# A change to a kernel

A Trainium2 kernel in raw Bass. Each change is traced through the code before it is run; then its result is given, and at the end why.

## The inputs

From the reference program:

~~~python
D_MODEL = 2048
BATCH = 1
SEQ = 256
DEPTH = 2
CHUNK = 64
N_MIXERS = 2
N_RET_LAYERS = (DEPTH + 1) // 2
N_SSD_LAYERS = DEPTH // 2
RMS_EPS = 1e-6
RET_HEAD_DK = 256
RET_HEADS = D_MODEL // RET_HEAD_DK
RET_QK = RET_HEADS * RET_HEAD_DK
RET_HEAD_DV = 2 * RET_HEAD_DK
RET_V = RET_HEADS * RET_HEAD_DV
RET_IN = 2 * RET_QK + 2 * RET_V
ROPE_BASE = 10000.0
GN_EPS = 1e-5
SSD_EXPAND = 2
SSD_D_INNER = SSD_EXPAND * D_MODEL
SSD_HEADDIM = 64
SSD_HEADS = SSD_D_INNER // SSD_HEADDIM
SSD_GROUPS = 8
SSD_HEADS_PER_GROUP = SSD_HEADS // SSD_GROUPS
SSD_STATE = 128
SSD_CONV_W = 4
SSD_CONV_DIM = SSD_D_INNER + 2 * SSD_GROUPS * SSD_STATE
SSD_IN = SSD_D_INNER + SSD_CONV_DIM + SSD_HEADS
SSD_NORM_GROUPS = SSD_GROUPS
D_FF = 4 * D_MODEL
kernel_name = "hybrid_retention_ssd_sandwich_trunk"
_drawn_inputs = setup_inputs
def setup_inputs(seed: int = 0) -> dict:
    key = jax.random.key(seed)
    ks = jax.random.split(key, 20)
    f32 = jnp.float32
    def nrm(k, shape, scale):
        return jax.random.normal(k, shape, f32) * scale
    def gain(k, shape):
        return 1.0 + 0.05 * jax.random.normal(k, shape, f32)
    x = jax.random.normal(ks[0], (BATCH, SEQ, D_MODEL), f32)
    norm_mix_pre = gain(ks[1], (DEPTH, D_MODEL))
    norm_mix_post = gain(ks[2], (DEPTH, D_MODEL))
    norm_ffn_pre = gain(ks[3], (DEPTH, D_MODEL))
    norm_ffn_post = gain(ks[4], (DEPTH, D_MODEL))
    ret_w_in = nrm(ks[5], (N_RET_LAYERS, D_MODEL, RET_IN), D_MODEL ** -0.5)
    ret_gn_w = gain(ks[6], (N_RET_LAYERS, RET_V))
    ret_w_out = nrm(ks[7], (N_RET_LAYERS, RET_V, D_MODEL), RET_V ** -0.5)
    ssd_w_in = nrm(ks[8], (N_SSD_LAYERS, D_MODEL, SSD_IN), D_MODEL ** -0.5)
    ssd_conv_w = nrm(ks[9], (N_SSD_LAYERS, SSD_CONV_W, SSD_CONV_DIM), SSD_CONV_W ** -0.5)
    ssd_conv_b = nrm(ks[10], (N_SSD_LAYERS, SSD_CONV_DIM), 0.02)
    dt0 = jnp.exp(jax.random.uniform(ks[11], (N_SSD_LAYERS, SSD_HEADS), f32,
                                     math.log(1e-3), math.log(1e-1)))
    ssd_dt_bias = dt0 + jnp.log(-jnp.expm1(-dt0))
    ssd_a_log = jnp.log(jax.random.uniform(ks[12], (N_SSD_LAYERS, SSD_HEADS), f32, 1.0, 16.0))
    ssd_d = gain(ks[13], (N_SSD_LAYERS, SSD_HEADS))
    ssd_norm_w = gain(ks[14], (N_SSD_LAYERS, SSD_D_INNER))
    ssd_w_out = nrm(ks[15], (N_SSD_LAYERS, SSD_D_INNER, D_MODEL), SSD_D_INNER ** -0.5)
    mlp_w_up = nrm(ks[16], (DEPTH, D_MODEL, D_FF), D_MODEL ** -0.5)
    mlp_w_down = nrm(ks[17], (DEPTH, D_FF, D_MODEL), D_FF ** -0.5)
    return {"x": x,
            "norm_mix_pre": norm_mix_pre, "norm_mix_post": norm_mix_post,
            "norm_ffn_pre": norm_ffn_pre, "norm_ffn_post": norm_ffn_post,
            "ret_w_in": ret_w_in, "ret_gn_w": ret_gn_w, "ret_w_out": ret_w_out,
            "ssd_w_in": ssd_w_in, "ssd_conv_w": ssd_conv_w, "ssd_conv_b": ssd_conv_b,
            "ssd_dt_bias": ssd_dt_bias, "ssd_a_log": ssd_a_log, "ssd_d": ssd_d,
            "ssd_norm_w": ssd_norm_w, "ssd_w_out": ssd_w_out,
            "mlp_w_up": mlp_w_up, "mlp_w_down": mlp_w_down}
def setup_inputs(seed=0):
    import zlib
    import numpy as np
    out = dict(_drawn_inputs(seed))
    spreads = {}
    factors = {'ssd_conv_b': 4.194, 'ssd_d': 3.108}
    for name, (base, spread) in spreads.items():
        noise = np.random.default_rng([zlib.crc32(name.encode()), seed]).standard_normal(out[name].shape)
        drawn = base * np.exp(spread * noise) if base else spread * noise
        out[name] = __import__('jax').numpy.asarray(drawn.astype(out[name].dtype))
    for name, factor in factors.items():
        out[name] = (out[name] * factor).astype(out[name].dtype)
    return out
~~~

## The kernel

This version passes the check below. Parts that the changes do not touch are left out, as marked.

~~~python
from contextlib import ExitStack
import numpy as np
import concourse.bass as bass
from concourse import mybir
ALU = mybir.AluOpType
ACT = mybir.ActivationFunctionType
AX_X = mybir.AxisListType.X
F32 = mybir.dt.float32
F32R = mybir.dt.float32r
BF16 = mybir.dt.bfloat16
P = 128
SEQ = 256
T = SEQ // P
D = 2048
KT = D // P
NB = 512
# ... lines 17 to 21 left out
NBANK = 4
DECAY_CHUNK = 64
HEADS = 8
DK = 256
DV = 512
PAIRS = HEADS // 2
INNER = 4096
GROUPS = 8
SHEADS = 64
HPG = SHEADS // GROUPS
HD = 64
TAPS = 4
CONV_KT = 48
FF_GROUPS = 4
RMS_EPS = 1e-6
# ... lines 37 to 50 stand in the diff
        self.full = turns * NBANK + (static + 1)
        self.turn = turns + static // NBANK
        self.static, self.turns = static, turns
    def __add__(self, n):
# ... lines 55 to 60 stand in the diff
    def next(self):
        self.n += 1
        return self.base + self.n
    def loop(self, i, per):
        self.start, self.per = self.base + self.n, per
        self.base, self.n = i * per + self.start, 0
    def end(self, times):
        assert self.n == self.per, (self.n, self.per)
        self.base, self.n = self.start + times * self.per, 0
def hybrid_trunk(nc, x, norm_mix_pre, norm_mix_post, norm_ffn_pre, norm_ffn_post, ret_w_in, ret_gn_w,
                 ret_w_out, ssd_w_in, ssd_conv_w, ssd_conv_b, ssd_dt_bias, ssd_a_log, ssd_d, ssd_norm_w,
                 ssd_w_out, mlp_w_up, mlp_w_down, rot_cos, rot_sin, ret_decay, masks, out):
    with ExitStack() as ctx:
        def sb(name, shape, dt=F32):
            return ctx.enter_context(nc.sbuf_tensor(name, shape, dt))
        def sem(name):
            return ctx.enter_context(nc.semaphore(name))
# ... lines 78 to 85 left out
        cols = sb("cols", [P, NCOLS])
        mask = sb("mask", [P, 3, P])
        ident, upto, after = mask[:, 0, :], mask[:, 1, :], mask[:, 2, :]
# ... lines 89 to 91 left out
        rstd = sb("rstd", [P, 8, T])
# ... lines 93 to 125 left out
        rows = part(10752, 4, P)
        acc = part(0, T, D)
        mw = part(4096, T, D)
        zt = part(8192, 2, 2, NB)
        wpost = part(10240, D)
# ... lines 131 to 154 left out
        gemm = ctx.enter_context(nc.psum_tensor("gemm", [P, 2, T, NB], F32))
        banks = ctx.enter_context(nc.psum_tensor("banks", [P, NBANK, NB], F32))
        raw_full = [sem(f"raw_full{i}") for i in range(RAW)]
        hi_ready, lo_ready, chunk_done = sem("hi_ready"), sem("lo_ready"), sem("chunk_done")
        drained = [sem(f"drained{i}") for i in range(2)]
# ... lines 160 to 169 stand in the diff
        head_rstd_ready, y_scaled = sem("head_rstd_ready"), sem("y_scaled")
        rms_cols_ready, ht_lo_ready = sem("rms_cols_ready"), sem("ht_lo_ready")
        conv_done = sem("conv_done")
        squared, acc_zero, mw_ready = sem("squared"), sem("acc_zero"), sem("mw_ready")
        dtw_hi_ready, dtw_lo_ready = sem("dtw_hi_ready"), sem("dtw_lo_ready")
        dt_abs, dt_exp, a_exp, da_ready = sem("dt_abs"), sem("dt_exp"), sem("a_exp"), sem("da_ready")
        woff_ready, conv_silu, bcg_ready = sem("woff_ready"), sem("conv_silu"), sem("bcg_ready")
        da_masked, m_done, x_ready, gated = sem("da_masked"), sem("m_done"), sem("x_ready"), sem("gated")
# ... lines 178 to 189 stand in the diff
            def load_unit(u, w, kt0, col):
                for c in range(CH):
                    free = u * CH + (c - RAW + 1)
                    if not isinstance(free, int) or free > 0:
                        sp.wait_ge(lo_ready, free)
                    sp.dma_start(w_raw[:, c % RAW, :, :],
                                 w[:, bass.ds(kt0 + CK * c, CK), bass.ds(col, NB)]
                                 ).then_inc(raw_full[c % RAW], 16)
            def load_pair(p):
                u = p * 6 + U_RET
                load_unit(u, w_in_v, 0, p * 512)
                if not isinstance(p, int):
                    f = Fill(F_RET + 3, (p - 1) * 3)
                    sp.wait_ge(consumed[f.bank], f.turn + 1)
# ... lines 204 to 210 left out
            def load_out(u0, w):
                for b in range(4):
                    for half in range(2):
                        load_unit(u0 + 2 * b + half, w, KT * half, NB * b)
            def load_mlp(u0, layer):
                with sp.Fori(0, FF_GROUPS) as g:
                    for j in range(4):
# ... lines 218 to 223 stand in the diff
                             ).then_inc(x_full[i], 16)
            load_pair(0)
            with sp.Fori(1, PAIRS) as p:
# ... lines 227 to 229 left out
            for k, col in enumerate((8192, 8704, 9216, 9728)):
                load_unit(U_SSD + k, w_si_v, 0, col)
            with sp.Fori(1, GROUPS + 1) as g1:
                load_unit(g1 * 2 + (U_SSD + 2), w_si_v, 0, g1 * NB + (INNER - NB))
                load_unit(g1 * 2 + (U_SSD + 3), w_si_v, 0, g1 * NB + (-NB))
# ... lines 235 to 241 stand in the diff
        @block.tensor
        def _(pe):
            def chunk(u, c, hi, lo, kt0, par, start, stop):
# ... lines 245 to 269 left out
            def unit(u, par, turn, hi=ut_hi, lo=ut_lo, kt0=0, start=True, stop=True, turned=False, before={}, after_={}):
                if start and (not isinstance(turn, int) or turn > 0):
                    pe.wait_ge(drained[par], turn * 4)
# ... lines 273 to 283 left out
            def free(f):
                if not isinstance(f.turn, int) or f.turn > 0:
                    pe.wait_ge(consumed[f.bank], f.turn)
            def turn_to_channels(f, src):
                free(f)
                for kk in range(2):
                    for t in range(T):
                        at = SEQ * kk + P * t
                        tr = pe.transpose(banks[:, f.bank, at:at + P], src(t, kk), ident)
                tr.then_inc(bank_full, 1)
            def norm_fill(phase, j):
# ... lines 295 to 310 stand in the diff
            def rms_fill(f, n, src):
                pe.wait_ge(rms_cols_ready, n)
                free(f)
# ... lines 314 to 325 stand in the diff
                    g = f + (2 * hh + mt)
                    free(g)
                    w = SEQ - P * mt
                    for k in range(2):
                        s_ = pe.matmul(banks[:, g.bank, 0:w], kt_[:, hh, k, P * mt:P * (mt + 1)],
                                       qt[:, hh, k, P * mt:SEQ], start=(k == 0), stop=(k == 1))
                    s_.then_inc(bank_full, 1)
            def values(p, fs, f, hh):
                for mt in range(T):
                    g = fs + (2 * hh + mt)
                    pe.wait_ge(consumed[g.bank], g.turn + 1)
                pe.wait_ge(drained[hh], (p * 3 + (B_RET + 1)) * 4 + 4)
                for t in range(T):
# ... lines 339 to 344 left out
                    v_.then_inc(bank_full, 1)
# ... lines 346 to 352 left out
            def pair_rest(p):
# ... lines 354 to 357 left out
                                              5: [lambda: scores(p, pair_fill(p, 0), 1)]})
                unit(u + 4, 0, b + 2)
                unit(u + 5, 1, b + 2, after_={1: [lambda: values(p, pair_fill(p, 0), pair_fill(p, 4), 0)],
# ... lines 361 to 367 stand in the diff
                pair_rest(p)
            def yt_wait(f):
                return [lambda: pe.wait_ge(consumed[f.bank], f.turn + 1)]
            def out_projection(u0, b0, tail0, tail1, waits0, waits1):
# ... lines 372 to 410 left out
            def dt_back():
# ... lines 412 to 415 left out
                for t in range(T):
                    tr = pe.transpose(banks[:, f.bank, SHEADS * t:SHEADS * (t + 1)],
                                      dt_t[0:SHEADS, P * t:P * (t + 1)], ident[0:SHEADS, 0:SHEADS])
                tr.then_inc(bank_full, 1)
            def decay_sums():
# ... lines 421 to 432 left out
            def group_seg(g, f, i):
                pe.wait_ge(da_masked, g * 4 + (i + 1))
                free(f + i)
                pe.matmul(banks[:, (f + i).bank, :], after, mm[:, i, :], start=True, stop=True
                          ).then_inc(bank_full, 1)
            def back_fills(g, f):
                pe.wait_ge(conv_silu, g * 2 + 10)
                for t in range(T):
# ... lines 441 to 444 left out
                    b_.then_inc(bank_full, 1)
            def group_y(g, f):
                pe.wait_ge(x_ready, g * 5 + 3)
                pe.wait_ge(m_done, g * 4 + 4)
                for t in range(T):
# ... lines 450 to 454 left out
                    y_.then_inc(bank_full, 1)
                free(f + 2)
                pe.matmul(banks[:, (f + 2).bank, :], cb[:, 1, :], xoff, start=True, stop=True
                          ).then_inc(bank_full, 1)
            def group_out(g, f):
                pe.wait_ge(group_scaled, g * 2 + 2)
                for i in range(2):
# ... lines 462 to 468 stand in the diff
                4: [lambda: group_cb(0, Fill(F_G0)), lambda: group_seg(0, Fill(F_G0 + 1), 0)],
                5: [lambda: group_seg(0, Fill(F_G0 + 1), 1)],
                6: [lambda: group_seg(0, Fill(F_G0 + 1), 2)],
                7: [lambda: group_seg(0, Fill(F_G0 + 1), 3)]})
            unit(U_SSD + 5, 1, B_SSD + 2, after_={6: [lambda: back_fills(0, Fill(F_G0 + 5))]})
            with pe.Fori(1, GROUPS) as g:
                def gf(idx):
                    return Fill(F_G1 + idx, (g - 1) * 3)
                unit_t(g * 2 + (U_SSD + 4), 0, g + (B_SSD + 2), after_={
                    2: [lambda: group_y(g - 1, gf(0))],
                    4: [lambda: group_cb(g, gf(3)), lambda: group_seg(g, gf(4), 0)],
                    5: [lambda: group_seg(g, gf(4), 1)],
# ... lines 481 to 491 stand in the diff
        @block.scalar
        def _(act):
            def slot(u, c):
# ... lines 495 to 508 left out
            def block_done(u):
                act.wait_ge(chunk_done, u * CH + CH)
            def split_fill(f, dst, k, col, ready):
                act.wait_ge(bank_full, f.full)
                if col is None:
                    act.activation(dst[:, bass.ds(k, 2), :].rearrange("p a b -> p (a b)"), banks[:, f.bank, :], ACT.Copy
                                   ).then_inc(ready, 1)
# ... lines 516 to 519 left out
                s_.then_inc(ready, 1)
            def square(src, t, total, n):
                if not isinstance(n, int) or n >= T:
                    act.wait_ge(squares_done, n - (T - 1))
                act.activation(junk[:, t, :], src, ACT.Square, accum_out=total).then_inc(squares_done, 1)
            def norm_hi(phase, j):
                split_fill(Fill(F_PHASE[phase] + j), ut_hi, 2 * j, COL_PRE[phase] + 2 * j, ut_hi_ready)
            def squares(phase, b):
# ... lines 528 to 534 stand in the diff
            def root(k):
                act.wait_ge(var_ready, k + 1)
                act.activation(std[:, k, :], var[:, k, :], ACT.Sqrt).then_inc(std_ready, 1)
# ... lines 538 to 546 stand in the diff
                for c, fs in more.items():
                    at[c] = list(fs) + at.get(c, [])
                unit(u, at)
            for i, (src, n) in enumerate((
                    (norm_mix_pre.rearrange("l (k c) -> (l k) c", c=P), 32),
                    (norm_ffn_pre.rearrange("l (k c) -> (l k) c", c=P), 32),
                    (ret_gn_w.rearrange("l (k c) -> (l k) c", c=P), 32),
# ... lines 554 to 565 stand in the diff
                act.dma_start(dst, src.to_broadcast([P, SHEADS])
                              ).then_inc(ssdc_full, 16)
            def load_wpost(src, f_or_u):
                act.wait_ge(chunk_done, f_or_u * CH)
# ... lines 570 to 576 stand in the diff
                block_done(u)
                act.wait_ge(rstd_ready, k + 1)
                for t in range(T):
                    act.activation(dst[:, t, :], gemm[:, par, t, :], func, scale=rstd[:, k, t:t + 1]
                                   ).then_inc(drained[par], 2)
# ... lines 582 to 607 left out
            def out_projection(u0, k, post, tail0, tail1):
                for b in range(4):
                    at = dict(tail0) if b == 0 else {0: [lambda b=b: square_block(u0 + 2 * b - 1, (b - 1) % 2, k, b - 1)]}
                    unit(u0 + 2 * b, at)
                    at = dict(tail1) if b == 0 else {}
# ... lines 613 to 617 left out
            def mlp(phase, u0, post):
                def hidden(g, j):
                    block_done(g * 8 + (u0 + j))
                    for i in range(2):
                        act.activation(zt[:, j % 2, i, :], gemm[:, j % 2, i, :], ACT.Relu).then_inc(drained[j % 2], 2)
# ... lines 623 to 627 left out
                def rest(g, last):
                    u = g * 8 + u0
                    for j in range(1, 5):
                        unit(u + j, {0: [lambda j=j: hidden(g, j - 1)], 2: [lambda j=j: hidden_hi(g, j - 1)]})
# ... lines 632 to 639 stand in the diff
                b_last = b0 + 4 * (FF_GROUPS - 1) + 2
                first_unit(phase, u0)
                with act.Fori(0, FF_GROUPS - 1) as g:
                    rest(g, False)
                    unit(g * 8 + (u0 + 8))
# ... lines 645 to 657 left out
            def exp_a():
                act.wait_ge(ssdc_full, 48)
                act.activation(a_bc, a_bc, ACT.Exp).then_inc(a_exp, 1)
            def exp_edges():
                f = Fill(F_DECAY)
                act.wait_ge(bank_full, f.full)
# ... lines 664 to 680 left out
            def group_root(g):
                act.wait_ge(group_var_ready, g + 1)
                act.activation(group_std[:, :], group_var[:, :], ACT.Sqrt).then_inc(group_std_ready, 1)
            def group_hi(g, f):
                for i in range(2):
                    split_fill(f + i, yt_hi, g * 4 + 2 * i, g * 4 + (COL_SN + 2 * i), yt_hi_ready)
# ... lines 687 to 705 left out
            def x_silu(g):
                return {3 + 2 * i: [lambda i=i: conv_out(g * 2 + 8, i, conv[:, 2 * i:2 * i + 2, :])] for i in range(2)}
            unit(U_SSD + 5, merged({0: [lambda: exp_seg(Fill(F_G0 + 1), 3)]}, x_silu(0)))
            with act.Fori(1, GROUPS) as g:
                def gf(idx):
                    return Fill(F_G1 + idx, (g - 1) * 3)
                u = g * 2 + (U_SSD + 4)
                unit(u, {0: [lambda: evacuate_block(u - 1, 1, sz, ACT.Silu, 4)],
                         5: [lambda: exp_seg(gf(4), 0)], 6: [lambda: exp_seg(gf(4), 1)],
# ... lines 715 to 725 stand in the diff
        def _(dve):
            steps = Steps()
            def slot(u, c):
# ... lines 729 to 739 left out
            def block_done(u):
                dve.wait_ge(chunk_done, u * CH + CH)
            def split_fill(f, hi, lo, k, col, ready, n):
                dve.wait_ge(ready, n)
                if col is None:
                    dve.tensor_tensor(lo[:, k:k + 2, :].rearrange("p a b -> p (a b)"), banks[:, f.bank, :],
                                      hi[:, k:k + 2, :].rearrange("p a b -> p (a b)").bitcast(F32),
                                      ALU.subtract).then_inc(consumed[f.bank], 1)
# ... lines 748 to 753 left out
                s_.then_inc(consumed[f.bank], 1)
            def norm_lo(phase, j):
                split_fill(Fill(F_PHASE[phase] + j), ut_hi, ut_lo, 2 * j, COL_PRE[phase] + 2 * j,
                           ut_hi_ready, 8 * phase + j + 1)
            def mean_square(k):
                n = steps.next()
                dve.tensor_reduce(var[:, k, :], ssq[:, k, :, :], AX_X, ALU.add).then_inc(dve_step, 1)
                dve.wait_ge(dve_step, n)
                dve.tensor_scalar(var[:, k, :], var[:, k, :], 1.0 / D, RMS_EPS, ALU.mult, ALU.add
                                  ).then_inc(var_ready, 1)
            def inverse(k):
                dve.wait_ge(std_ready, k + 1)
                dve.reciprocal(rstd[:, k, :], std[:, k, :]).then_inc(rstd_ready, 1)
            def pre_norm(phase):
                dve.wait_ge(squares_done, squares_before(2 * phase) + 8)
                mean_square(2 * phase)
                inverse(2 * phase)
                if phase % 2 == 1:
                    dve.wait_ge(rstd_ready, 2 * phase + 1)
                    n = steps.next()
# ... lines 774 to 809 stand in the diff
                dve.wait_ge(rstd_ready, k + 1)
                dve.tensor_copy(dst, rstd[:, k, :].unsqueeze(2).to_broadcast([P, T, P])).then_inc(rms_cols_ready, 1)
            def scale_tables():
                dve.wait_ge(rot_full, 32)
                f = Fill(F_ROW0)
                dve.wait_ge(bank_full, f.full)
                n = steps.next()
                dve.tensor_tensor(cos_t, cos_t, banks[:, f.bank, 0:SEQ], ALU.mult).then_inc(dve_step, 1)
                dve.tensor_tensor(sin_t, sin_t, banks[:, f.bank, 0:SEQ], ALU.mult).then_inc(consumed[f.bank], 1)
                dve.wait_ge(dve_step, n)
                dve.wait_ge(consumed[f.bank], f.turn + 1)
            def rotate(p, k):
# ... lines 822 to 824 left out
                for hh in range(2):
# ... lines 826 to 829 left out
                    r_.then_inc(drained[k], 2)
# ... lines 831 to 880 left out
            first_unit(0, U_RET)
            pair_rest(0)
            with dve.Fori(1, PAIRS) as p:
                steps.loop(p - 1, 8)
                unit(p * 6 + U_RET, pair_tail(p - 1))
# ... lines 886 to 906 stand in the diff
                    for i in range(2):
                        dve.wait_ge(ht_hi_ready, (g + (phase // 2) * FF_GROUPS) * 8 + (2 * j + i + 1))
                        k = 4 * j + 2 * i
# ... lines 910 to 912 left out
                def add_block(u, d):
                    block_done(u)
                    dve.wait_ge(acc_zero, phase // 2 + 1)
                    for t in range(T):
                        a = acc[:, t, NB * d:NB * (d + 1)]
                        dve.scalar_tensor_tensor(out=a, in0=gemm[:, d % 2, t, :], scalar=inv_ms[:, phase // 2, t:t + 1],
                                                 in1=a, op0=ALU.mult, op1=ALU.add).then_inc(drained[d % 2], 2)
                def rest(g):
                    u = g * 8 + u0
                    for j in range(1, 5):
# ... lines 923 to 936 stand in the diff
                dve.tensor_tensor(yt_lo[:, 28:32, :].rearrange("p a b -> p (a b)"), dt_raw.rearrange("p a b -> p (a b)"),
                                  yt_hi[:, 28:32, :].rearrange("p a b -> p (a b)").bitcast(F32), ALU.subtract
                                  ).then_inc(dtw_lo_ready, 1)
            def chained(make):
                n = steps.next()
                make().then_inc(dve_step, 1)
                dve.wait_ge(dve_step, n)
            def dt_input():
                f = Fill(F_DT_BACK)
                dve.wait_ge(bank_full, f.full)
                dve.wait_ge(rstd_ready, 5)
                dve.wait_ge(ssdc_full, 48)
# ... lines 949 to 951 left out
                s_.then_inc(consumed[f.bank], 1)
                dve.wait_ge(consumed[f.bank], f.turn + 1)
# ... lines 954 to 1055 left out
            def group_lo(g, f):
                for i in range(2):
                    split_fill(f + i, yt_hi, yt_lo, g * 4 + 2 * i, g * 4 + (COL_SN + 2 * i),
                               yt_hi_ready, g * 2 + (16 + i + 1))
# ... lines 1060 to 1083 left out
            with dve.Fori(1, GROUPS) as g:
                steps.loop(g - 1, 13)
                def gf(idx):
                    return Fill(F_G1 + idx, (g - 1) * 3)
                u = g * 2 + (U_SSD + 4)
                unit(u, {3: [lambda: gather_y(g - 1, gf(0))],
                         5: [lambda: mask_cb(gf(3))]})
                unit(u + 1, merged(x_conv(g), {
                    0: [lambda: weigh_scores(gf(4), gf(3), 0),
# ... lines 1093 to 1113 stand in the diff
                    pool.wait_ge(drained[k], (p * 3 + B_RET) * 4 + 2 * (hh + 1))
                    for i in range(2):
                        pool.tensor_tensor(dst[:, hh, i, :], rot_a[:, hh, SEQ * i:SEQ * (i + 1)],
                                           rot_b[:, hh, SEQ * (1 - i):SEQ * (2 - i)], (ALU.subtract, ALU.add)[i]
                                           ).then_inc(rot_done, 1)
            def heads_scale(p):
                pool.wait_ge(head_rstd_ready, p + 1)
                for i in range(4):
                    if i % 2 == 0:
                        f = Fill(F_RET + 4 + i, p * 3)
                        pool.wait_ge(consumed[f.bank], f.turn + 1)
                        f = f + 1
                        pool.wait_ge(consumed[f.bank], f.turn + 1)
                    y = sg[:, i // 2, i % 2, :]
                    pool.tensor_tensor(y, y, head_rstd[:, i:i + 1].to_broadcast([P, NB]), ALU.mult).then_inc(y_scaled, 1)
            with pool.Fori(0, PAIRS) as p:
# ... lines 1130 to 1137 stand in the diff
                        for i in range(2):
                            pool.wait_ge(drained[j % 2], (g * 4 + (b0 + j // 2)) * 4 + 2 * (i + 1))
                            z = zt[:, j % 2, i, :]
                            pool.tensor_tensor(z, z, z, ALU.mult).then_inc(squared, 1)
                pool.wait_ge(wpost_full, 16 * (phase + 1))
                for d in range(4):
                    for t in range(T):
                        pool.wait_ge(drained[d % 2], (b0 + 14 + d // 2) * 4 + 2 * (t + 1))
# ... lines 1146 to 1151 stand in the diff
            def mask_da(g):
                for i in range(4):
                    t, q = i // 2, i % 2
                    pool.tensor_tensor(mm[:, i, :].rearrange("p (a b) -> p a b", a=4),
                                       upto.unsqueeze(1).to_broadcast([P, 4, P]),
                                       da[:, t, bass.ds(g * HPG + 4 * q, 4)].unsqueeze(2).to_broadcast([P, 4, P]),
                                       ALU.mult).then_inc(da_masked, 1)
            def x_products(g, back):
# ... lines 1160 to 1163 left out
                for t in range(T):
                    f = back + t
                    pool.wait_ge(consumed[f.bank], f.turn + 1)
# ... lines 1167 to 1173 left out
            def gate(g, f):
# ... lines 1175 to 1181 left out
                pool.tensor_tensor(yy[:, 1, :], yy[:, 1, :], sz[:, 1, :], ALU.mult).then_inc(gated, 1)
            def group_scale(g):
                pool.wait_ge(group_rstd_ready, g + 1)
                for t in range(T):
                    pool.tensor_tensor(yy[:, t, :], yy[:, t, :], group_rstd[:, t:t + 1].to_broadcast([P, NB]),
                                       ALU.mult).then_inc(group_scaled, 1)
# ... lines 1188 to 1193 left out
            with pool.Fori(1, GROUPS) as g:
                def gf(idx):
                    return Fill(F_G1 + idx, (g - 1) * 3)
# ... lines 1197 to 1199 left out
                pool.wait_ge(bank_full, gf(2).full)
                mask_da(g)
                gate(g - 1, gf(0))
                steps.end(GROUPS - 1)
                group_scale(g - 1)
            x_products(7, Fill(F_GTAIL - 2))
# ... lines 1206 to 1211 stand in the diff
_OUTS = [((1, SEQ, D), "float32")]
def _constants():
    f32 = np.float32
# ... lines 1215 to 1224 left out
    masks = np.stack([i[:, None] == i[None, :], i[:, None] <= i[None, :], i[:, None] > i[None, :]], axis=1)
# ... lines 1226 to 1231 left out
def kernel(**inputs):
# ... lines 1233 to 1239 left out
    for name, a in named:
        arrays[f"in_{name}_dram"] = a
        args.append(nc.dram_tensor(f"in_{name}_dram", a.shape, _mybir.dt.from_np(a.dtype), kind="ExternalInput").ap())
    for i, (shape, dtype) in enumerate(_OUTS):
        dt = _mybir.dt.from_np(_np.dtype(dtype))
        args.append(nc.dram_tensor(f"out_{i}_dram", shape, dt, kind="ExternalOutput").ap())
# ... lines 1246 to 1249 left out
~~~

## The check

Each version is built for the chip and then run in the instruction-level simulator with its race detector on. The run must end, and the outputs must be finite and agree with the reference within bounds. A version can fail by a data race, a semaphore race, a deadlock, NaN or inf, wrong values, a read of memory that it has not written, or a refusal by the build. The simulator fills memory that was never written with NaN and refuses most reads of bytes that still belong to an earlier tile. The race detector takes semaphore waits and drains, with what follows from them, as order. Queue order serves between TensorE's matmuls and transposes, except in the row-tile case below; on another engine it does not order a compute instruction's write after an earlier compute instruction's read, whatever the distance. It also counts as data races, when nothing orders them, two engines on one PSUM bank and 32-partition quadrant, reads included; two matmuls from different row tiles of one tiling mode into one bank and quadrant; and two Pool instructions in which different Q7 cores both read or both write the same 16 partitions, the cores being counted from each operand's start partition. A wait on an engine's compute instruction covers its earlier compute instructions. Most reads of SBUF or PSUM bytes last written under another tensor's name are refused, padding included.

## Change 1, to the kernel above

~~~diff
--- before.py
+++ after.py
@@ -37,14 +37,25 @@
 GN_EPS = 1e-5
 U_RET, U_RET_OUT, U_MLP0, U_SSD, U_SSD_OUT, U_MLP1, U_END = 0, 24, 32, 64, 84, 92, 124
 B_RET, B_RET_OUT, B_MLP0, B_SSD, B_SSD_OUT, B_MLP1 = 0, 12, 14, 30, 40, 42
-F_COLS, F_PHASE0, F_ROW0, F_RET, F_PHASE1, F_PHASE2 = 0, 1, 9, 10, 58, 66
-F_DT, F_DT_BACK, F_ROW2, F_DECAY, F_G0, F_G1, F_GTAIL, F_PHASE3 = 74, 75, 76, 77, 78, 85, 169, 174
+F_PHASE0 = 0
+F_ROW0 = F_PHASE0 + 8
+F_RET = F_ROW0 + 1
+F_PHASE1 = F_RET + 12 * PAIRS
+F_PHASE2 = F_PHASE1 + 8
+F_DT = F_PHASE2 + 8
+F_DT_BACK, F_ROW2, F_DECAY = F_DT + 1, F_DT + 2, F_DT + 3
+F_G0 = F_DECAY + 1
+F_G1 = F_G0 + 7
+F_GTAIL = F_G1 + 12 * (GROUPS - 1)
+F_PHASE3 = F_GTAIL + 5
 F_PHASE = (F_PHASE0, F_PHASE1, F_PHASE2, F_PHASE3)
-COL_PRE = (0, 32, 16, 48)
+COL_FFN = 32
+COL_PRE = (0, COL_FFN, 16, COL_FFN + 16)
 COL_GN = 64
 COL_SN = 96
 COL_CONV = 128
 NCOLS = COL_CONV + (TAPS + 1) * CONV_KT
+CONST_LOADS = 7
 class Fill:
     def __init__(self, static, turns=0):
         self.bank = static % NBANK
@@ -55,6 +66,15 @@
         return Fill(self.static + n, self.turns)
 def squares_before(k):
     return 8 * k + (2 * GROUPS if k > 4 else 0)
+def residual_source(k, b, t, drained, mw_ready):
+    if k % 4 == 1:
+        return drained[b % 2], 4 * ((B_RET_OUT if k == 1 else B_SSD_OUT) + b // 2) + 2 * (t + 1)
+    return mw_ready, 8 * (k // 4) + 2 * b + t + 1
+def pool_from(k):
+    return 5 if k == 7 else 2
+def residual_counts(k, j):
+    f = pool_from(k)
+    return ((2 + 8) * (k // 2) + j + 1 + min(j + 1, f), (8 - 2) * (k // 2) + max(j + 1 - f, 0))
 class Steps:
     def __init__(self):
         self.base, self.n = 0, 0
@@ -160,10 +180,11 @@
         bank_full = sem("bank_full")
         consumed = [sem(f"consumed{i}") for i in range(NBANK)]
         x_full = [sem(f"x_full{i}") for i in range(4)]
-        const_full, rot_full, ssdc_full = sem("const_full"), sem("rot_full"), sem("ssdc_full")
+        mask_full, const_full, cols_full, cols_ready = sem("mask_full"), sem("const_full"), sem("cols_full"), sem("cols_ready")
+        rot_full, ssdc_full = sem("rot_full"), sem("ssdc_full")
         decay_full, wpost_full, dtw_full = sem("decay_full"), sem("wpost_full"), sem("dtw_full")
         ut_hi_ready, yt_hi_ready, ht_hi_ready = sem("ut_hi_ready"), sem("yt_hi_ready"), sem("ht_hi_ready")
-        h_ready, squares_done = sem("h_ready"), sem("squares_done")
+        h_dve_ready, h_pool_ready, squares_done = sem("h_dve_ready"), sem("h_pool_ready"), sem("squares_done")
         var_ready, std_ready, rstd_ready = sem("var_ready"), sem("std_ready"), sem("rstd_ready")
         dve_step, pool_step = sem("dve_step"), sem("pool_step")
         rot_done, head_var_ready, head_std_ready = sem("rot_done"), sem("head_var_ready"), sem("head_std_ready")
@@ -178,12 +199,31 @@
         group_var_ready = sem("group_var_ready")
         group_std_ready, group_rstd_ready = sem("group_std_ready"), sem("group_rstd_ready")
         group_scaled, out_done = sem("group_scaled"), sem("out_done")
+        def residual_half(engine, k, j, t):
+            ready, n = residual_source(k, j // 2, t, drained, mw_ready)
+            engine.wait_ge(ready, n)
+            c = slice(SEQ * j, SEQ * (j + 1))
+            if engine is nc.gpsimd:
+                n = pool_steps.next()
+                engine.tensor_tensor(mw[:, t, c], mw[:, t, c], rstd[:, k, t:t + 1].to_broadcast([P, SEQ]), ALU.mult
+                                     ).then_inc(pool_step, 1)
+                engine.wait_ge(pool_step, n)
+                engine.tensor_tensor(h[:, t, c], h[:, t, c], mw[:, t, c], ALU.add).then_inc(h_pool_ready, 1)
+            else:
+                engine.scalar_tensor_tensor(out=h[:, t, c], in0=mw[:, t, c], scalar=rstd[:, k, t:t + 1], in1=h[:, t, c],
+                                            op0=ALU.mult, op1=ALU.add).then_inc(h_dve_ready, 1)
+        def wait_h(engine, k, j):
+            n_dve, n_pool = residual_counts(k, j)
+            engine.wait_ge(h_dve_ready, n_dve)
+            if n_pool > 0:
+                engine.wait_ge(h_pool_ready, n_pool)
         w_in_v = ret_w_in[0].rearrange("(k p) n -> p k n", p=P)
         w_ro_v = ret_w_out[0].rearrange("(k p) n -> p k n", p=P)
         w_si_v = ssd_w_in[0].rearrange("(k p) n -> p k n", p=P)
         w_so_v = ssd_w_out[0].rearrange("(k p) n -> p k n", p=P)
         w_up_v = [mlp_w_up[i].rearrange("(k p) n -> p k n", p=P) for i in range(2)]
         w_dn_v = [mlp_w_down[i].rearrange("(k p) n -> p k n", p=P) for i in range(2)]
+        pool_steps = Steps()
         block = ctx.enter_context(nc.Block())
         @block.sync
         def _(sp):
@@ -218,6 +258,7 @@
                         load_unit(g * 8 + (u0 + j), w_up_v[layer], 0, g * 2048 + NB * j)
                     for j in range(4):
                         load_unit(g * 8 + (u0 + 4 + j), w_dn_v[layer], g * KT, NB * j)
+            sp.dma_start(mask[:, :, :], masks.rearrange("p (a b) -> p a b", a=3)).then_inc(mask_full, 16)
             for i in range(4):
                 sp.dma_start(h[:, :, NB * i:NB * (i + 1)],
                              x[0].rearrange("(t p) d -> p t d", p=P)[:, :, NB * i:NB * (i + 1)]
@@ -235,7 +276,7 @@
             load_out(U_SSD_OUT, w_so_v)
             load_mlp(U_MLP1, 1)
             for i in range(4):
-                sp.wait_ge(h_ready, 24 + 2 * (i + 1))
+                wait_h(sp, 7, 2 * i + 1)
                 sp.dma_start(out[0].rearrange("(t p) d -> p t d", p=P)[:, :, NB * i:NB * (i + 1)],
                              h[:, :, NB * i:NB * (i + 1)]).then_inc(out_done, 16)
             sp.wait_ge(out_done, 64)
@@ -295,16 +336,28 @@
                 if phase == 0:
                     pe.wait_ge(x_full[j // 2], 16)
                 else:
-                    pe.wait_ge(h_ready, 8 * (phase - 1) + 2 * (j // 2) + 2)
+                    wait_h(pe, 2 * phase - 1, j)
                 turn_to_channels(Fill(F_PHASE[phase] + j),
                                  lambda t, kk: h[:, t, P * (2 * j + kk):P * (2 * j + kk + 1)])
             def ut_ready(phase, j):
                 f = Fill(F_PHASE[phase] + j)
                 pe.wait_ge(consumed[f.bank], f.turn + 1)
+            def columns(loads, parts):
+                pe.wait_ge(const_full, loads)
+                at = 0
+                for i, n in enumerate(parts):
+                    tr = pe.transpose(gemm[:, 1, 0, at:at + n], rows[0:n, i, :], ident[0:n, 0:n])
+                    at += n
+                tr.then_inc(cols_full, 1)
             def first_unit(phase, u, turn, more={}):
-                for j in range(3):
+                for j in range(2):
                     norm_fill(phase, j)
+                if phase == 0:
+                    columns(16, (COL_FFN,))
                 aft = {c: [lambda c=c: norm_fill(phase, c + 3)] for c in range(5)}
+                aft[0].insert(0, lambda: norm_fill(phase, 2))
+                if phase == 0:
+                    aft[2] += [lambda: pe.wait_ge(cols_ready, 1), lambda: columns(16 * CONST_LOADS, (128, 96, 96, 48))]
                 for c, fs in more.items():
                     aft[c] = aft.get(c, []) + list(fs)
                 unit_t(u, 0, turn, before={c: [lambda c=c: ut_ready(phase, c)] for c in range(CH)}, after_=aft)
@@ -314,12 +367,6 @@
                 for t in range(T):
                     tr = pe.transpose(banks[:, f.bank, P * t:P * (t + 1)], src[:, t, :], ident)
                 tr.then_inc(bank_full, 1)
-            pe.wait_ge(const_full, 16 * 10)
-            at = 0
-            for i, n in enumerate((128, 96, 96, 48)):
-                tr = pe.transpose(banks[:, 0, at:at + n], rows[0:n, i, :], ident[0:n, 0:n])
-                at += n
-            tr.then_inc(bank_full, 1)
             def scores(p, f, hh):
                 pe.wait_ge(rot_done, p * 8 + (4 + 2 * (hh + 1)))
                 for mt in range(T):
@@ -361,7 +408,9 @@
                                               3: [lambda: values(p, pair_fill(p, 0), pair_fill(p, 4), 1)]})
             def pair_tail(p):
                 return {5: [lambda: heads_out(pair_fill(p, 8), p, 0)], 7: [lambda: heads_out(pair_fill(p, 8), p, 1)]}
+            pe.wait_ge(mask_full, 16)
             first_unit(0, U_RET, B_RET)
+            pe.wait_ge(cols_ready, 2)
             pair_rest(0)
             with pe.Fori(1, PAIRS) as p:
                 unit_t(p * 6 + U_RET, 0, p * 3 + B_RET, after_=pair_tail(p - 1))
@@ -462,7 +511,7 @@
                     turn_to_channels(f + i, lambda t, kk: yy[:, t, P * (2 * i + kk):P * (2 * i + kk + 1)])
             first_unit(2, U_SSD, B_SSD, {6: [dt_product]})
             unit_t(U_SSD + 1, 1, B_SSD, after_={0: [dt_back], 1: [lambda: rms_fill(Fill(F_ROW2), 2, rms_cols2)],
-                                                6: [decay_sums]})
+                                                7: [decay_sums]})
             unit_t(U_SSD + 2, 0, B_SSD + 1)
             unit_t(U_SSD + 3, 1, B_SSD + 1)
             unit_t(U_SSD + 4, 0, B_SSD + 2, after_={
@@ -481,11 +530,11 @@
                     6: [lambda: group_seg(g, gf(4), 2)],
                     7: [lambda: group_seg(g, gf(4), 3)]})
                 unit(g * 2 + (U_SSD + 5), 1, g + (B_SSD + 2), after_={
-                    2: [lambda: group_out(g - 1, gf(8))],
+                    4: [lambda: group_out(g - 1, gf(8))],
                     6: [lambda: back_fills(g, gf(10))]})
             out_projection(
                 U_SSD_OUT, B_SSD_OUT, {2: [lambda: group_y(7, Fill(F_GTAIL))]},
-                {2: [lambda: group_out(7, Fill(F_GTAIL + 3))]},
+                {4: [lambda: group_out(7, Fill(F_GTAIL + 3))]},
                 {0: [w for j in range(2) for w in yt_wait(Fill(F_G1 + 72 + 8 + j))]},
                 {6 + j: yt_wait(Fill(F_GTAIL + 3 + j)) for j in range(2)})
             mlp(3, U_MLP1, B_MLP1)
@@ -528,7 +577,7 @@
                 if phase == 0:
                     act.wait_ge(x_full[b], 16)
                 else:
-                    act.wait_ge(h_ready, 8 * (phase - 1) + 2 * b + 2)
+                    wait_h(act, 2 * phase - 1, 2 * b + 1)
                 for t in range(T):
                     square(h[:, t, NB * b:NB * (b + 1)], t, ssq[:, 2 * phase, t, b:b + 1],
                            squares_before(2 * phase) + 2 * b + t)
@@ -538,9 +587,9 @@
             def first_unit(phase, u, more={}):
                 if phase > 0:
                     root(2 * phase - 1)
-                for j in range(3):
+                for j in range(2):
                     norm_hi(phase, j)
-                at = {c: [lambda c=c: norm_hi(phase, c + 3)] for c in range(5)}
+                at = {c: [lambda c=c: norm_hi(phase, c + 2)] for c in range(6)}
                 for b, c in enumerate((1, 3, 4, 5)):
                     at.setdefault(c, []).append(lambda b=b: squares(phase, b))
                 at.setdefault(7, []).append(lambda: root(2 * phase))
@@ -554,12 +603,12 @@
                     (ssd_norm_w.rearrange("l (k c) -> (l k) c", c=P), 32))):
                 act.dma_start(rows[32 * i:32 * (i + 1), 0, :], src).then_inc(const_full, 16)
             conv_rows = ssd_conv_w[0].rearrange("a (k c) -> a k c", c=P)
-            for i in range(TAPS):
-                act.dma_start(rows[CONV_KT * (i % 2):CONV_KT * (i % 2 + 1), 1 + i // 2, :], conv_rows[i]
+            taps = ssd_conv_w[0].rearrange("a (k c) -> (a k) c", c=P)
+            for i in range(2):
+                act.dma_start(rows[0:2 * CONV_KT, 1 + i, :], taps[2 * CONV_KT * i:2 * CONV_KT * (i + 1), :]
                               ).then_inc(const_full, 16)
             act.dma_start(rows[0:CONV_KT, 3, :], ssd_conv_b.rearrange("l (k c) -> (l k) c", c=P)
                           ).then_inc(const_full, 16)
-            act.dma_start(mask[:, :, :], masks.rearrange("p (a b) -> p a b", a=3)).then_inc(const_full, 16)
             act.dma_start(cos_t, rot_cos[:, :]).then_inc(rot_full, 16)
             act.dma_start(sin_t, rot_sin[:, :]).then_inc(rot_full, 16)
             for dst, src in ((d_bc, ssd_d), (a_bc, ssd_a_log), (dtb_bc, ssd_dt_bias)):
@@ -570,7 +619,7 @@
                 act.dma_start(wpost, src.to_broadcast([P, D])).then_inc(wpost_full, 16)
             for c in range(LEAD):
                 slot(-1, CH - LEAD + c)
-            act.wait_ge(consumed[0], 1)
+            act.wait_ge(cols_ready, 1)
             def pair_fill(p, idx):
                 return Fill(F_RET + idx, p * 3)
             def evacuate_block(u, par, dst, func, k):
@@ -632,8 +681,8 @@
                     for j in range(1, 4):
                         unit(u + 4 + j, {2: [lambda j=j: square_acc(j - 1)]} if last else {})
                 def square_acc(d):
-                    act.wait_ge(drained[d % 2], (b_last + d // 2) * 4 + 4)
                     for t in range(T):
+                        act.wait_ge(drained[d % 2], (b_last + d // 2) * 4 + 2 * (t + 1))
                         square(acc[:, t, NB * d:NB * (d + 1)], t, ssq[:, 2 * phase + 1, t, d:d + 1],
                                squares_before(2 * phase + 1) + 2 * d + t)
                 b0 = B_MLP0 if phase == 1 else B_MLP1
@@ -715,11 +764,11 @@
                          7: [lambda: exp_seg(gf(4), 2), lambda: group_square(g - 1)]})
                 unit(u + 1, merged({0: [lambda: exp_seg(gf(4), 3)]}, {
                     1: [lambda: group_root(g - 1)],
-                    3: [lambda: group_hi(g - 1, gf(8))]}, x_silu(g)))
+                    5: [lambda: group_hi(g - 1, gf(8))]}, x_silu(g)))
             out_projection(U_SSD_OUT, 5, norm_mix_post[1:2, :], {
                 0: [lambda: evacuate_block(U_SSD + 19, 1, sz, ACT.Silu, 4)],
                 7: [lambda: group_square(7)]},
-                {1: [lambda: group_root(7)], 3: [lambda: group_hi(7, Fill(F_GTAIL + 3))]})
+                {1: [lambda: group_root(7)], 5: [lambda: group_hi(7, Fill(F_GTAIL + 3))]})
             mlp(3, U_MLP1, norm_ffn_post[1:2, :])
             root(7)
         @block.vector
@@ -774,36 +823,43 @@
                     r = rstd[:, 2 * phase, :]
                     dve.tensor_tensor(inv_ms[:, phase // 2, :], r, r, ALU.mult).then_inc(dve_step, 1)
                     dve.wait_ge(dve_step, n)
-            def residual(k, b):
-                dve.wait_ge(rstd_ready, k + 1)
-                for t in range(T):
-                    hb = h[:, t, NB * b:NB * (b + 1)]
-                    dve.scalar_tensor_tensor(out=hb, in0=mw[:, t, NB * b:NB * (b + 1)], scalar=rstd[:, k, t:t + 1],
-                                             in1=hb, op0=ALU.mult, op1=ALU.add).then_inc(h_ready, 1)
-            def first_unit(phase, u, more={}):
+            def residual(k, j):
+                if j == 0:
+                    dve.wait_ge(rstd_ready, k + 1)
+                for t in range(2 if j < pool_from(k) else 1):
+                    residual_half(dve, k, j, t)
+            def post_norm(k):
+                dve.wait_ge(squares_done, squares_before(k) + 8)
+                mean_square(k)
+                inverse(k)
+            def first_unit(phase, u, more={}, late=()):
+                at = {c: [lambda c=c: norm_lo(phase, c + 2)] for c in range(6)}
                 if phase > 0:
-                    mean_square(2 * phase - 1)
-                    inverse(2 * phase - 1)
-                    residual(2 * phase - 1, 0)
-                norm_lo(phase, 0)
-                if phase > 0:
-                    residual(2 * phase - 1, 1)
-                norm_lo(phase, 1)
-                norm_lo(phase, 2)
-                at = {c: [lambda c=c: norm_lo(phase, c + 3)] for c in range(5)}
-                if phase > 0:
-                    at[0].append(lambda: residual(2 * phase - 1, 2))
-                    at[2].append(lambda: residual(2 * phase - 1, 3))
+                    k = 2 * phase - 1
+                    post_norm(k)
+                    residual(k, 0)
+                    residual(k, 1)
+                    norm_lo(phase, 0)
+                    residual(k, 2)
+                    residual(k, 3)
+                    norm_lo(phase, 1)
+                    at[0] += [lambda: residual(k, 4), lambda: residual(k, 5)] + list(late)
+                    at[1] += [lambda: residual(k, 6), lambda: residual(k, 7)]
+                else:
+                    norm_lo(phase, 0)
+                    norm_lo(phase, 1)
+                    at[4].append(lambda: copy_columns(1, COL_FFN, NCOLS))
                 at.setdefault(7, []).append(lambda: pre_norm(phase))
                 for c, fs in more.items():
                     at[c] = list(fs) + at.get(c, [])
                 unit(u, at)
+            def copy_columns(n, a, b):
+                dve.wait_ge(cols_full, n + 1)
+                dve.tensor_copy(cols[:, a:b], gemm[:, 1, 0, a:b]).then_inc(cols_ready, 1)
+                dve.wait_ge(cols_ready, n + 1)
             for c in range(LEAD):
                 slot(-1, CH - LEAD + c)
-            dve.wait_ge(bank_full, 1)
-            dve.tensor_copy(cols[:, 0:COL_CONV], banks[:, 0, 0:COL_CONV])
-            dve.tensor_copy(cols[:, COL_CONV:NCOLS], banks[:, 0, COL_CONV:NCOLS]).then_inc(consumed[0], 1)
-            dve.wait_ge(consumed[0], 1)
+            copy_columns(0, 0, COL_FFN)
             def pair_fill(p, idx):
                 return Fill(F_RET + idx, p * 3)
             def spread_rms(k, dst):
@@ -886,21 +942,22 @@
                 heads_lo(p - 1, 1)
                 pair_rest(p)
                 steps.end(PAIRS - 1)
+            def weigh_tile(par, b, n, t):
+                dve.wait_ge(squares_done, squares_before(1 if n == 1 else 5) + 2 * b + t + 1)
+                dve.tensor_tensor(mw[:, t, NB * b:NB * (b + 1)], gemm[:, par, t, :],
+                                  wpost[:, NB * b:NB * (b + 1)], ALU.mult).then_inc(drained[par], 2)
             def weigh_block(u, par, b, n):
                 block_done(u)
-                dve.wait_ge(squares_done, squares_before(1 if n == 1 else 5) + 2 * b + 2)
                 dve.wait_ge(wpost_full, 16 * n)
                 for t in range(T):
-                    dve.tensor_tensor(mw[:, t, NB * b:NB * (b + 1)], gemm[:, par, t, :],
-                                      wpost[:, NB * b:NB * (b + 1)], ALU.mult).then_inc(drained[par], 2)
+                    weigh_tile(par, b, n, t)
             def out_projection(u0, b0, n, tail0, tail1):
                 for b in range(4):
                     at = dict(tail0) if b == 0 else {0: [lambda b=b: weigh_block(u0 + 2 * b - 1, (b - 1) % 2, b - 1, n)]}
                     unit(u0 + 2 * b, at)
                     unit(u0 + 2 * b + 1, tail1 if b == 0 else {})
-                weigh_block(u0 + 7, 1, 3, n)
-                for par in range(2):
-                    dve.wait_ge(drained[par], 4 * (b0 + 2))
+                block_done(u0 + 7)
+                weigh_tile(1, 3, n, 0)
             out_projection(U_RET_OUT, B_RET_OUT, 1, pair_tail(3), {0: [lambda: heads_lo(3, 1)]})
             def mlp(phase, u0, b0):
                 def hidden_lo(g, j):
@@ -923,14 +980,12 @@
                         unit(u + j, {3: [lambda j=j: hidden_lo(g, j - 1)]})
                     for j in range(1, 4):
                         unit(u + 4 + j, {0: [lambda j=j: add_block(u + 3 + j, j - 1)]})
-                first_unit(phase, u0)
+                first_unit(phase, u0, late=[lambda: weigh_tile(1, 3, phase, 1)])
                 with dve.Fori(0, FF_GROUPS - 1) as g:
                     rest(g)
                     unit(g * 8 + (u0 + 8), {0: [lambda: add_block(g * 8 + (u0 + 7), 3)]})
                 rest(FF_GROUPS - 1)
                 add_block(u0 + 31, 3)
-                dve.wait_ge(squares_done, squares_before(2 * phase + 1) + 8)
-                dve.wait_ge(mw_ready, (phase // 2 + 1) * 8)
             mlp(1, U_MLP0, B_MLP0)
             def dt_lo():
                 dve.wait_ge(dtw_hi_ready, 1)
@@ -1093,21 +1148,20 @@
                         lambda: weigh_scores(gf(4), gf(3), 1), lambda: group_variance(g - 1)],
                     1: [lambda: weigh_scores(gf(4), gf(3), 2), lambda: weigh_scores(gf(4), gf(3), 3),
                         lambda: group_inverse(g - 1)],
-                    3: [lambda: group_lo(g - 1, gf(8))],
+                    5: [lambda: group_lo(g - 1, gf(8))],
                     7: [lambda: x_back(gf(10))]}))
                 steps.end(GROUPS - 1)
             out_projection(U_SSD_OUT, B_SSD_OUT, 3, {
                 3: [lambda: gather_y(7, Fill(F_GTAIL))]},
                 {0: [lambda: group_variance(7)], 1: [lambda: group_inverse(7)],
-                 3: [lambda: group_lo(7, Fill(F_GTAIL + 3))]})
+                 5: [lambda: group_lo(7, Fill(F_GTAIL + 3))]})
             mlp(3, U_MLP1, B_MLP1)
-            mean_square(7)
-            inverse(7)
-            for b in range(4):
-                residual(7, b)
+            post_norm(7)
+            for j in range(8):
+                residual(7, j)
         @block.gpsimd
         def _(pool):
-            steps = Steps()
+            steps = pool_steps
             def rotate_add(p, k):
                 dst = (qt, kt_)[k]
                 for hh in range(2):
@@ -1130,8 +1184,12 @@
                 rotate_add(p, 0)
                 rotate_add(p, 1)
                 heads_scale(p)
+            def residual(k):
+                pool.wait_ge(rstd_ready, k + 1)
+                for j in range(pool_from(k), 8):
+                    residual_half(pool, k, j, 1)
             def mlp(phase, u0, b0):
-                pool.wait_ge(h_ready, 8 * phase)
+                residual(2 * phase - 1)
                 pool.memset(acc, 0.0).then_inc(acc_zero, 1)
                 with pool.Fori(0, FF_GROUPS) as g:
                     for j in range(4):
@@ -1146,6 +1204,7 @@
                         c = slice(NB * d, NB * (d + 1))
                         pool.tensor_tensor(mw[:, t, c], acc[:, t, c], wpost[:, c], ALU.mult).then_inc(mw_ready, 1)
             mlp(1, U_MLP0, B_MLP0)
+            residual(3)
             def copy_bc(g):
                 pool.tensor_copy(bcg[:, 0, :], bt[:, g, :])
                 pool.tensor_copy(bcg[:, 1, :], ct[:, g, :]).then_inc(bcg_ready, 1)
@@ -1206,6 +1265,7 @@
             gate(7, Fill(F_GTAIL))
             group_scale(7)
             mlp(3, U_MLP1, B_MLP1)
+            residual(7)
 _INS = ["x", "norm_mix_pre", "norm_mix_post", "norm_ffn_pre", "norm_ffn_post", "ret_w_in", "ret_gn_w", "ret_w_out",
         "ssd_w_in", "ssd_conv_w", "ssd_conv_b", "ssd_dt_bias", "ssd_a_log", "ssd_d", "ssd_norm_w", "ssd_w_out",
         "mlp_w_up", "mlp_w_down"]
~~~

### Trace

1. Hunks in order.
   - Fill constants: F_COLS goes, the F_ bases are derived, and COL_FFN = 32 and CONST_LOADS = 7 appear.
   - Helpers residual_source, pool_from and residual_counts are added.
   - Semaphores: mask_full, cols_full, cols_ready, h_dve_ready and h_pool_ready appear; h_ready goes.
   - residual_half, wait_h and a shared pool_steps are added.
   - SP loads mask first on mask_full; the output stores use wait_h.
   - PE: `columns` runs twice into gemm[:, 1, 0], the third norm fill moves after chunk 0, and the old prologue transposes go.
   - PE, ACT and DVE: decay_sums moves from slot 6 to 7; group_out goes 2 to 4, group_hi and group_lo 3 to 5.
   - ACT: taps load in two DMAs, the mask DMA goes, and the wait on consumed[0] becomes one on cols_ready.
   - ACT square_acc waits tile by tile on drained.
   - DVE: residual runs by 256-column pieces, weigh_tile of block 3, t = 1 moves into the next phase, copy_columns is added, and closing waits go.
   - Pool: residual takes some t = 1 halves.

2. Fill numbering: 0, 8, 9, 9 + 48 = 57, 65, 73, then 74, 75, 76, 77, 84, 84 + 84 = 168, 173. Each is the old base less one, which agrees with removing fill 0. Turns come from static // 4, and the old increments on bank_full and consumed[0] from the prologue go too. The numbering holds.

3. residual_counts, run for k = 1 (f = 2). DVE issues two tiles for j = 0, 1 and one for j = 2..7, giving 2, 4, 5, 6, 7, 8, 9, 10. The formula `j + 1 + min(j + 1, f)` gives the same numbers. Pool issues j = 2..7, six, against max(j + 1 - 2, 0) = 6 at j = 7. For k = 3 the bases are 10 and 6; for k = 7 they are 30 and 18, followed by 13 DVE and 3 Pool increments (f = 5). Counts agree.

4. residual_source: for k = 1 and b = 3, `4 * (12 + 1) + 2 * (t + 1)` is 54 or 56 on drained[1]. Blocks b = 1 and 3 on parity 1 are turns 12 and 13, so 54 is tile 0 and 56 is tile 1. For k = 3 the waits are mw_ready 2b + t + 1, matching Pool's order d, then t. Correct.

5. Does the deferred `weigh_tile(1, 3, phase, 1)` deadlock? It sits in DVE chunk 0 after residual 5. Pool's j = 6, t = 1 waits for drained[1] = 56, and PE needs that piece only in norm_fill(6), after chunk 3. The next parity-1 unit waits for drained[1] >= 56 after the first unit. The square it waits on comes before post_norm's wait for all eight. No cycle. Whether wpost can be reloaded before that tile depends on load_wpost callers that are left out.

6. Is the later third fill a cycle? Fills 0 and 1 precede the unit. After chunk 0 PE runs fills 2 and 3, needing residuals 2 and 3; DVE issues its halves before norm_lo(1), and Pool's need only rstd_ready and drained. ACT's norm_hi(2) in slot 0 waits for PE's chunk 0, whose weights come from the LEAD slots issued earlier. PE needs ut_ready(2) only before chunk 2. This closes, apart from the unit bodies left out.

7. Initial columns. PE calls `columns(16, (COL_FFN,))`, which does `pe.wait_ge(const_full, loads)` and then transposes rows[0:32, 0, :]. The intent is that 16 means the first DMA (norm_mix_pre) has landed. Who increments const_full? The ACT loop runs `act.dma_start(rows[32 * i:32 * (i + 1), 0, :], src).then_inc(const_full, 16)` for i = 0..3; two tap loads and one bias load follow on the same semaphore. Total 7 * 16 = 112, equal to 16 * CONST_LOADS.

8. Is anything waited for between those seven? The printed ACT lines go from one dma_start to the next with no wait_ge, so all seven may be in flight. The Trainium skill's DMA page, on why a DMA increments by 16, says each of up to 16 DMA engines posts its own +1 and that two in-flight DMAs on one semaphore can fill each other's count; completion is also not FIFO per issuing engine. So 16 may be reached by norm_ffn_pre alone, or by parts of several loads. Issue order on ACT's queue supplies nothing here.

9. Could another line make 16 mean the first load? Before this call PE waits on mask_full and x_full, both fed by SP's DMAs, and on nothing tied to norm_mix_pre. Nor does const_full's later wait of 112 help, since it follows the first read. The old code waited once for 16 * 10, the full total of its ten loads, which only one set of increments could meet. Of the printed waits, rot_full 32 and ssdc_full 48 are likewise totals, and x_full has one semaphore per load. The wait for 16 is therefore one that different increments can meet, on every run. Its consequence is that PE's transpose of rows[0:32, 0, :] is unordered with the first DMA's write.

10. Rest of columns. The second call writes 128 + 96 + 96 + 48 = 368 = NCOLS columns, within one 512-word bank, after `pe.wait_ge(cols_ready, 1)`; DVE then copies 32:368. Unit 1 reuses that gemm bank only after `pe.wait_ge(cols_ready, 2)`. PE writing against DVE reading is ordered. ident is read after mask_full 16, a single load. Taps flattened as (a k) put rows 0..95 and 96..191 in the same places as before.

11. Pool's residual_half uses two tensor_tensor instructions on SBUF with a pool_step wait between them, a legal form with the needed wait. `engine is nc.gpsimd` assumes the block hands over that same object; nothing printed settles this. It would matter in every one of Pool's `residual` calls.

12. Removed waits: DVE's closing drained waits are replaced by residual_source, and the h_ready wait before memset(acc) by rstd_ready in Pool's residual, which follows all squares. mean_square(7) still waits for squares through post_norm. These close on the printed lines.

13. Ranking: the const_full wait for 16 is met at the start of PE's program and is certain on every schedule, because seven unordered DMAs increment the semaphore. It should be reported at the wait, as a semaphore race, before the unordered read of rows is counted as a data race. The open point in step 5 comes much later. The forecast is a failure by semaphore race.

Verdict before the run: it fails with a semaphore race (chance of passing: 6 in 100).

### Result

The version failed with a semaphore race.

~~~text
SemaphoreRace: PE (I-2181) waits for semaphore $119 const_full >= 16, which can be met by Activation (I-13056) (incremented it to 16) and also by Activation (I-13061) (incremented it to 96): on hardware the wait may pass after either.
~~~

## Trying a fix

Step 9 found it: $119 is const_full, I-2181 is the wait of `columns(16, (COL_FFN,))`, and I-13056 and I-13061 are two of ACT's seven loads, which carry the count to 16 and 96. The norm_mix_pre load needs its own semaphore.

~~~diff
--- before.py
+++ after.py
@@ -56,5 +56,5 @@
 COL_CONV = 128
 NCOLS = COL_CONV + (TAPS + 1) * CONV_KT
-CONST_LOADS = 7
+CONST_LOADS = 6
 class Fill:
     def __init__(self, static, turns=0):
@@ -182,5 +182,5 @@
         x_full = [sem(f"x_full{i}") for i in range(4)]
         mask_full, const_full, cols_full, cols_ready = sem("mask_full"), sem("const_full"), sem("cols_full"), sem("cols_ready")
-        rot_full, ssdc_full = sem("rot_full"), sem("ssdc_full")
+        rot_full, ssdc_full, pre_full = sem("rot_full"), sem("ssdc_full"), sem("pre_full")
         decay_full, wpost_full, dtw_full = sem("decay_full"), sem("wpost_full"), sem("dtw_full")
         ut_hi_ready, yt_hi_ready, ht_hi_ready = sem("ut_hi_ready"), sem("yt_hi_ready"), sem("ht_hi_ready")
@@ -343,6 +343,6 @@
                 f = Fill(F_PHASE[phase] + j)
                 pe.wait_ge(consumed[f.bank], f.turn + 1)
-            def columns(loads, parts):
-                pe.wait_ge(const_full, loads)
+            def columns(full, loads, parts):
+                pe.wait_ge(full, loads)
                 at = 0
                 for i, n in enumerate(parts):
@@ -354,9 +354,10 @@
                     norm_fill(phase, j)
                 if phase == 0:
-                    columns(16, (COL_FFN,))
+                    columns(pre_full, 16, (COL_FFN,))
                 aft = {c: [lambda c=c: norm_fill(phase, c + 3)] for c in range(5)}
                 aft[0].insert(0, lambda: norm_fill(phase, 2))
                 if phase == 0:
-                    aft[2] += [lambda: pe.wait_ge(cols_ready, 1), lambda: columns(16 * CONST_LOADS, (128, 96, 96, 48))]
+                    aft[2] += [lambda: pe.wait_ge(cols_ready, 1),
+                               lambda: columns(const_full, 16 * CONST_LOADS, (128, 96, 96, 48))]
                 for c, fs in more.items():
                     aft[c] = aft.get(c, []) + list(fs)
@@ -602,5 +603,5 @@
                     (ret_gn_w.rearrange("l (k c) -> (l k) c", c=P), 32),
                     (ssd_norm_w.rearrange("l (k c) -> (l k) c", c=P), 32))):
-                act.dma_start(rows[32 * i:32 * (i + 1), 0, :], src).then_inc(const_full, 16)
+                act.dma_start(rows[32 * i:32 * (i + 1), 0, :], src).then_inc(pre_full if i == 0 else const_full, 16)
             conv_rows = ssd_conv_w[0].rearrange("a (k c) -> a k c", c=P)
             taps = ssd_conv_w[0].rearrange("a (k c) -> (a k) c", c=P)
~~~

Only the norm_mix_pre load can now bring its semaphore to 16, and the other six loads reach 96 together, which the second `columns` call waits for in full. PE has by then also seen the first load. One more semaphore is the only new resource. The remaining risk is a fault that the first one hid: the reload of wpost against the deferred `weigh_tile`, resting on lines not printed. Chance of passing: 80 in 100.

The patched version passed the check.

The run confirms the cause and bears out the forecast, though the patched version was not run on a chip. The patch cures the fault: each of the two waits now counts a full total, 16 or 96. It keeps the early first `columns` call and gives up only one more semaphore. The pass also bears on the forecast's open risk, as far as the simulator shows; no run tested it alone.

## Why change 1 failed

The Trainium skill's DMA page decides the case: a DMA's increment comes as separate +1 writes from up to 16 engines, DMAs in flight on one semaphore can fill each other's count, and completion is not FIFO per issuing engine. Before the change, one wait for the total of all ten loads protected these lines.

The result on a chip could be wrong: PE may transpose rows of `rows[0:32, 0, :]` that have not landed.

The trace in hindsight. Steps 7 to 9 decided it, and they hold. Steps 5 and 6 rested partly on left-out lines, the `load_wpost` callers and the unit bodies, and step 11 left open whether `engine is nc.gpsimd` holds. The patch edits none of those places and the patched version passed, so in the simulator the deferred `weigh_tile`, the later third fill and the Pool halves did no harm. Step 6 is wrong in one detail: for k = 3 Pool's halves wait on `mw_ready` and not on `drained`, as step 4 says; Pool raises `mw_ready` itself earlier, in `mlp(1, U_MLP0, B_MLP0)`, so no cycle follows. The trace named no second fault, and the run showed none.

To carry over. When a wait counts only some of a semaphore's DMA increments, check that every increment it does not count is ordered after the wait or after the increments it counts; otherwise a count below the total does not identify which load has landed.
